# A change to a kernel

A Trainium2 kernel in raw Bass. Each change is traced through the code before it is run; then its result is given, and at the end why.

## The inputs

From the reference program:

~~~python
D_MODEL = 1024
BATCH = 1
SEQ = 256
DEPTH = 2
SC_WIDTH = D_MODEL // 2
SC_KERNEL = 3
MLA_HEADS = 8
MLA_NOPE = 64
MLA_ROPE = 32
MLA_V = 64
MLA_Q_RANK = 384
MLA_KV_RANK = 256
ROPE_BASE = 10000.0
Q_BLOCK = 128
IN_COLS = 3 * SC_WIDTH + MLA_Q_RANK + MLA_KV_RANK + MLA_ROPE
MIX_WIDTH = SC_WIDTH + MLA_HEADS * MLA_V
CONF_KERNEL = 31
CONF_WIDTH = D_MODEL
D_FF = 4 * D_MODEL
N_EVEN = (DEPTH + 1) // 2
N_ODD = DEPTH // 2
EPS = 1e-6
DEPTH_2 = 1
HEAD_DIM = 64
ROPE_THETA = 10000.0
NORM_EPS = 1e-6
NEG_INF = -1e30
DIFF_HEADS = 4
DIFF_V_DIM = 2 * HEAD_DIM
DIFF_WIDTH = DIFF_HEADS * DIFF_V_DIM
NSA_HEADS = 8
NSA_KV_GROUPS = 2
NSA_HEADS_PER_GROUP = NSA_HEADS // NSA_KV_GROUPS
NSA_WIDTH = NSA_HEADS * HEAD_DIM
KV_COLS = NSA_KV_GROUPS * HEAD_DIM
CMP_BLOCK = 32
CMP_STRIDE = 16
CMP_HIDDEN = 4 * HEAD_DIM
SLC_BLOCK = 64
SLC_TOPK = 16
WINDOW = 512
NSA_Q_BLOCK = 64
N_BRANCHES = 3
MIX_WIDTH_2 = DIFF_WIDTH + NSA_WIDTH
_drawn_inputs = setup_inputs
def setup_inputs(seed=0):
    out = dict(first_inputs(seed))
    for name, value in second_inputs(seed + 1).items():
        if name != "x":
            out[name + "_2"] = value
    return out
def setup_inputs(seed=0):
    import zlib
    import numpy as np
    out = dict(_drawn_inputs(seed))
    spreads = {}
    factors = {'even_q_norm': 8.0,
     'even_kv_norm': 7.534,
     'odd_b_pw1': 3.904,
     'odd_ln_b': 4.138,
     'lambda_q1_2': 200.0,
     'lambda_q2_2': 8.0,
     'lambda_k2_2': 8.0,
     'diff_subln_2': 3.244,
     'k_cmp_pos_2': 64.0,
     'v_cmp_pos_2': 4.585,
     'ffn_post_norm_2': 3.014,
     'lambda_k1_2': 8.0,
     'k_cmp_w1_2': 5.223,
     'k_cmp_w2_2': 5.025}
    for name, (base, spread) in spreads.items():
        noise = np.random.default_rng([zlib.crc32(name.encode()), seed]).standard_normal(out[name].shape)
        drawn = base * np.exp(spread * noise) if base else spread * noise
        out[name] = jnp.asarray(drawn.astype(out[name].dtype))
    for name, factor in factors.items():
        out[name] = (out[name] * factor).astype(out[name].dtype)
    return out
~~~

## The kernel

This version passes the check below. Parts that the changes do not touch are left out, as marked.

~~~python
from contextlib import ExitStack
import numpy as np
import concourse.bass as bass
# ... lines 4 to 9 stand in the diff
AX = mybir.AxisListType.X
ds = bass.ds
P = 128
T = 256
M = T // P
D = 1024
KD = D // P
# ... lines 17 to 23 left out
MLP_BLOCKS = 4096 // 512
# ... lines 25 to 30 left out
PE_TAPS = [(4, t) for t in range(SHARED_TAPS)] + [(c, t) for c in (5, 6, 7) for t in range(31)]
# ... lines 32 to 37 left out
PIECE = 2048
RING = 4
FF_RING = 3
C_ID, C_CAUSAL = 0, 128
# ... lines 42 to 68 left out
FIRST = {}
_n = 0
for _name, _count in STAGES:
    FIRST[_name] = _n
# ... lines 73 to 76 left out
class Steps:
    def __init__(self, eng, sem):
        self.eng, self.sem, self.count, self.turn, self.per = eng, sem, 0, None, 0
    def link(self, ins):
        self.count += 1
        ins.then_inc(self.sem, 1)
        self.eng.wait_ge(self.sem, self.count if self.turn is None else self.turn * self.per + self.count)
# ... lines 84 to 89 left out
def two_blocks(nc, a, out):
    with ExitStack() as ctx:
        def sb(name, shape, dt=F32):
            return ctx.enter_context(nc.sbuf_tensor(name, shape, dt))
        sems = {}
        def S(name):
            if name not in sems:
                sems[name] = ctx.enter_context(nc.semaphore(name))
            return sems[name]
        raw = [sb(f"raw{i}", [P, PIECE]) for i in range(RING)]
        w_hi = [sb(f"w_hi{i}", [P, PIECE], F32R) for i in range(RING)]
        w_lo = [sb(f"w_lo{i}", [P, PIECE], F32R) for i in range(RING)]
        x = sb("x_res", [P, M, D])
        act_hl = sb("act_hl", [P, KD, 2 * T], F32R)
# ... lines 104 to 113 left out
        ident = cst[:, C_ID:C_ID + P]
        causal = cst[:, C_CAUSAL:C_CAUSAL + P]
# ... lines 116 to 169 left out
        hce = nrm[0:30, 1, 0:512].rearrange("p (a n) -> p a n", a=2)
        hid = nrm[0:30, 1, 512:1024].rearrange("p (a n) -> p a n", a=2)
        kcT = nrm[:, 0, 896:926]
        w2k = sb("w2k", [P, 2, 2, HD])
        w2v = sb("w2v", [P, 2, HD])
        gates = sb("gates", [P, M, 24])
# ... lines 176 to 181 stand in the diff
        junk = AR(0, M, D)
        ss = st[:, 0:2]
        rstd = st[:, 2:4]
        mhalf = st[:, 4:12]
        ss4, rs4 = st[:, 12:16], st[:, 16:20]
        mv = st[:, 20:24].rearrange("p (m c) -> p m c", m=2)
# ... lines 188 to 208 left out
        ps = ctx.enter_context(nc.psum_tensor("ps", [P, 8, 512], F32))
        ACC, UP = 0, 4
        TURN_BANK = (ACC, ACC, ACC, ACC, UP, ACC)
        def tall_out(bank, m, width=1024):
            return ps[:, bank + 2 * m:bank + 2 * m + 2, :].rearrange("p b n -> p (b n)")[:, 0:width]
        def turned(bank, k0, n):
            v = ps[:, bank:bank + 4, :].rearrange("p b (h t) -> p (b h) t", h=2)
            return v[:, k0:k0 + n, :]
        def turned_tile(bank, m, j):
            return ps[:, bank + 2 * m + j, :].rearrange("p (k t) -> p k t", k=4)
# ... lines 219 to 227 left out
        w_in_2, w_out_2 = view_k(a["w_in_2"][0]), view_k(a["w_out_2"][0])
# ... lines 229 to 273 left out
        with nc.Block() as block:
# ... lines 275 to 378 left out
            def _(gp):
                me = Steps(gp, S("pool_step"))
                cursor = [0]
                def hi(n):
                    gp.wait_ge(S(f"landed{slot_of(n)}"), landed_at(n))
                    if n >= back(n):
                        gp.wait_ge(S("pe_piece"), n - back(n) + 1)
                    w = width_of(n)
                    gp.tensor_scalar(w_hi[slot_of(n)][:, 0:w], raw[slot_of(n)][:, 0:w], 1.0, 0.0,
                                     ALU.mult, ALU.add).then_inc(S("w_hi"), 1)
                def hi_until(n):
                    while cursor[0] <= min(n, N_PIECES - 1):
                        hi(cursor[0])
                        cursor[0] += 1
                def hi_in_loop(n, turn, per):
                    each = landed_at(n + per) - landed_at(n)
                    gp.wait_ge(S(f"landed{slot_of(n)}"), turn * each + landed_at(n))
                    gp.wait_ge(S("pe_piece"), turn * per + (n - back(n) + 1))
                    gp.sem_inc(S("pool_turn"), 1)
                    gp.tensor_scalar(w_hi[slot_of(n)][:, :], raw[slot_of(n)][:, :], 1.0, 0.0,
                                     ALU.mult, ALU.add).then_inc(S("w_hi"), 1)
                def rsqrt(dst, src, parts, sem):
                    for c0, c1, scale in parts:
                        me.link(gp.tensor_scalar(src[:, c0:c1], src[:, c0:c1], scale, EPS, ALU.mult, ALU.add))
                    n = parts[-1][1]
                    gp.tensor_tensor(dst[:, 0:n], src[:, 0:n], mhalf[:, 0:n], ALU.pow).then_inc(sem, 1)
                me.link(gp.memset(mhalf, -0.5))
                gp.memset(ones[:, :], 1.0).then_inc(S("ones"), 1)
                squares = [0]
                def row_rsqrt(dst, sums, m):
                    squares[0] += 2
                    gp.wait_ge(S("ssq"), squares[0])
                    h = sums[:, 2 * m:2 * m + 1]
                    me.link(gp.tensor_scalar(h, h, sums[:, 2 * m + 1:2 * m + 2], EPS, ALU.add, ALU.add))
                    gp.tensor_tensor(dst[:, m:m + 1], h, mhalf[:, 0:1], ALU.pow).then_inc(S("rstd"), 1)
# ... lines 414 to 430 stand in the diff
                hi_until(FIRST["w_in_conv"] + 2)
                gp.wait_ge(S("lat_ssq"), 4)
                rsqrt(rs4, ss4, [(0, 2, 1.0 / QR), (2, 4, 1.0 / KVR)], S("lat_rstd"))
                def mlp(n0, s):
                    hi_until(n0 + 3)
                    with gp.Fori(0, MLP_BLOCKS - 1) as i:
# ... lines 437 to 443 left out
                def convolve(n, c=POOL_TILE):
                    for t in range(taps[0], min(taps[0] + n, TAPS)):
                        src, w = upad[:, c, t:t + T], dwcol(t, c)
                        if t == 0:
                            gp.wait_ge(S("u"), POOL_TILE // 2 + 1)
                            me.link(gp.tensor_scalar(cv[:, POOL_TILE, :], src, w, vcol("b_dw", POOL_TILE),
                                                     ALU.mult, ALU.add))
                        else:
                            me.link(gp.tensor_scalar(tap, src, w, 0.0, ALU.mult, ALU.add))
                            me.link(gp.tensor_tensor(cv[:, c, :], cv[:, c, :], tap, ALU.add))
                    taps[0] = min(taps[0] + n, TAPS)
                hi_until(FIRST["pw1"] + 6)
                for n in range(FIRST["pw1"] + 7, FIRST["pw2"] + 4):
                    convolve(2)
                    hi_until(n)
                convolve(TAPS)
                gp.wait_ge(S("conv_early"), 1)
                taps[0] = EARLY_TAPS
                convolve(TAPS, DVE_TILES[0])
                gp.sem_inc(S("conv_pool"), 1)
                for m in range(M):
                    gp.wait_ge(S("ln_stats"), m + 1)
                    me.link(gp.tensor_scalar(ss[:, m:m + 1], mv[:, m, 1:2], EPS, None, ALU.add))
                    gp.tensor_tensor(rstd[:, m:m + 1], ss[:, m:m + 1], mhalf[:, 0:1], ALU.pow)\
# ... lines 468 to 470 left out
                hi_until(FIRST["w_out_2"] + 3)
                gp.wait_ge(S("diff_ssq"), 1)
# ... lines 473 to 475 left out
                with gp.Fori(0, FF_BLOCKS - 2) as i:
                    for j in range(3):
# ... lines 478 to 480 left out
                        gp.wait_ge(S(f"landed{slot_of(q)}"), i * each + base)
                        gp.wait_ge(S("pe_piece"), i * 3 + (q - FF_RING + 1))
                        gp.sem_inc(S("pool_turn"), 1)
# ... lines 484 to 490 left out
            def _(dve):
# ... lines 492 to 500 left out
                def lo_until(n):
                    while cursor[0] <= min(n, N_PIECES - 1):
                        lo(cursor[0])
                        cursor[0] += 1
# ... lines 505 to 516 left out
                def piece_done(n, turn=0, per=0):
                    dve.wait_ge(S("pe_piece"), turn * per + n + 1)
                def act_lo(src, k0, n, count, scale=1.0):
                    dve.wait_ge(S("act_hi"), count)
                    dst, high = act_hl[:, k0:k0 + n, T:2 * T], act_hl[:, k0:k0 + n, 0:T].bitcast(F32)
# ... lines 522 to 525 left out
                norms, rsts, outs, ssqs = [0], [0], [0], [0]
# ... lines 527 to 530 left out
                half = (slice(0, 512), slice(512, D))
                def gain_half(m, h):
                    return tt(nrm[:, m, half[h]], tall_out(ACC, m)[:, half[h]], gain[norms[0] % 4][:, half[h]], ALU.mult)
                def post_gain(m, h=None):
                    if m == 0:
                        g = norms[0]
                        dve.wait_ge(S("tile_out"), outs[0] + 1)
                        dve.wait_ge(S(f"gain{g % 4}"), 16 * (g // 4 + 1))
                        outs[0] += 1
# ... lines 540 to 545 left out
                def post_add(m):
                    next_rstd()
                    for h in half:
                        stt(x[:, m, h], nrm[:, m, h], rs_post[:, m:m + 1], x[:, m, h], ALU.mult, ALU.add)\
                            .then_inc(S("x_new"), 1)
                def pre_tile(m, g):
# ... lines 552 to 555 left out
                    for h in half:
                        stt(nrm[:, m, h], x[:, m, h], rs_pre[:, m:m + 1], gain[g % 4][:, h], ALU.mult, ALU.mult)\
                            .then_inc(S("normed"), 1)
                def low_tile(m, bank, halves=(0, 1)):
                    for j in halves:
                        his[0] += 1
                        dve.wait_ge(S("act_hi"), his[0])
                        k = slice(4 * j, 4 * j + 4)
                        tt(act_hl[:, k, T + m * P:T + (m + 1) * P], turned_tile(bank, m, j),
                           act_hl[:, k, m * P:(m + 1) * P].bitcast(F32), ALU.subtract).then_inc(S("act_lo"), 1)
                def boundary(s, last):
                    g = norms[0]
                    lo_until(last + 1)
# ... lines 569 to 578 stand in the diff
                        lo_until(last + 3)
                    pre_tile(1, g + 1)
                    if s == 4:
                        lo_until(last + 4)
                    else:
                        lo_half(last + 2, 0)
                    low_tile(1, TURN_BANK[s])
                    if s != 4:
                        lo_half(last + 2, 1)
                    norms[0] += 2
                    dve.sem_inc(S("gain_used"), 2)
                def rope(dst, src, cos, sin, ta, tb, half):
                    idx = (slice(None),) * (len(dst.shape) - 1)
                    first, second = idx + (slice(0, half),), idx + (slice(half, 2 * half),)
                    link(tt(ta, src, cos, ALU.mult))
                    link(tt(tb[first], src[second], sin[first], ALU.mult))
                    link(tt(tb[second], src[first], sin[second], ALU.mult))
# ... lines 596 to 599 left out
                lo_until(1)
                low_tile(1, ACC)
                norms[0] = 1
                dve.sem_inc(S("gain_used"), 1)
# ... lines 604 to 608 left out
                lo_until(3)
# ... lines 610 to 614 left out
                for i, quarter in enumerate((0.25, 0.0)):
                    turns = rt[:, 2 + i:3 + i, 0:32].rearrange("p o (m f) -> p (o m) f", m=2)
                    red = rt[:, 4 + i:5 + i, 0:32].rearrange("p o (m f) -> p (o m) f", m=2)
                    link(tsc(turns, ang, 1.0 / (2 * float(np.pi)), quarter, ALU.mult, ALU.add))
                    link(tsc(turns, turns, ROUND, -ROUND, ALU.add, ALU.add))
                    link(stt(red, turns, -TWO_PI[0], ang, ALU.mult, ALU.add))
                    link(stt(red, turns, -TWO_PI[1], red, ALU.mult, ALU.add))
                    link(stt(red, turns, -TWO_PI[2], red, ALU.mult, ALU.add))
# ... lines 623 to 625 left out
                link(dve.tensor_copy(cs1[:, 0, :, 16:32], cs1[:, 0, :, 0:16]))
                link(tsc(cs1[:, 1, :, 0:16], cs1[:, 1, :, 16:32], -1.0, None, ALU.mult))
                link(stt(rt[:, 6:8, :].rearrange("p a b -> p (a b)"), bc[:, 768:832], 1.0, bc[:, 832:896],
                         ALU.mult, ALU.mult, accum_out=lam4[:, 0:1]))
                stt(rt[:, 6:8, :].rearrange("p a b -> p (a b)"), bc[:, 896:960], 1.0, bc[:, 960:1024],
                    ALU.mult, ALU.mult, accum_out=lam4[:, 1:2]).then_inc(S("lam_sums"), 1)
# ... lines 632 to 637 stand in the diff
                    return ps[:, bank:bank + 4, 0:T]
                def wide_sum(b, dst):
                    lo_until(W_IN_WIDE[b] + 4)
                    dve.wait_ge(S("half_copied"), b + 1)
                    return tt(dst, halves(UP), ctmp, ALU.add)
                wide_sum(0, gate_b).then_inc(S("wide_read"), 1)
                lo_until(FIRST["w_in_conv"] + 2)
# ... lines 645 to 656 left out
                for i, (k, n) in enumerate(((0, 2), (2, 2), (4, 1))):
# ... lines 658 to 662 left out
                dve.sem_inc(S("wide_read"), 1)
# ... lines 664 to 674 left out
                for t in range(3):
                    if t == 2:
                        lo_until(FIRST["w_ukv"])
# ... lines 678 to 686 left out
                for j in range(4):
                    dve.wait_ge(S("k_turned"), j + 1)
                    dve.tensor_copy(kT1[0:QKD, 2 * j:2 * j + 2, :],
                                    ps[0:QKD, UP + j, :].rearrange("p (h t) -> p h t", h=2)).then_inc(S("kT"), 1)
# ... lines 691 to 761 left out
                for b in range(4):
# ... lines 763 to 770 left out
                    bank = (UP, ACC)[b % 2]
# ... lines 772 to 781 left out
                dve.sem_inc(S("conv_early"), 1)
# ... lines 783 to 796 left out
                for m in range(M):
                    dve.wait_ge(S("ln_rstd"), m + 1)
                    tsc(nrm[:, m, :], tall_out(ACC, m), mv[:, m, 0:1], rstd[:, m:m + 1], ALU.subtract, ALU.mult)\
                        .then_inc(S("normed"), 1)
# ... lines 801 to 825 left out
                dve.sem_inc(S("roped"), 1)
# ... lines 827 to 847 left out
                dve.sem_inc(S("flat"), 1)
# ... lines 849 to 862 left out
                dve.sem_inc(S("roped"), 1)
                for m in range(M):
# ... lines 865 to 870 left out
                    dve.sem_inc(S("nq_roped"), 1)
# ... lines 872 to 920 left out
                def compressed_kv():
                    dve.wait_ge(S("cmp_kv"), 1)
                    tsc(kcT, ps[:, UP + 2, 0:30], 0.5, None, ALU.mult).then_inc(S("kcT"), 1)
# ... lines 924 to 958 left out
                for t in range(HEADS + 2):
                    if t == DH + 1:
                        dve.wait_ge(S("pcm_turned"), 1)
                        dve.tensor_copy(pcT, ps[:, UP, 0:256]).then_inc(S("pcT"), 1)
# ... lines 963 to 998 left out
                def silu_gate(i):
                    for j in range(2):
                        dve.wait_ge(S("ff_half"), 2 * i + j + 1)
                        dst = (gsum, usum)[j]
                        tt(dst, ps[:, UP + 2 * j:UP + 2 * j + 2, 0:T], htmp[:, 2 * j:2 * j + 2, :], ALU.add)\
# ... lines 1004 to 1011 left out
                lo_until(f0 + 2)
                silu_gate(0)
                lo_until(f0 + 3)
# ... lines 1015 to 1024 left out
                lo_until(N_PIECES - 2)
                silu_gate(FF_BLOCKS - 1)
                ff_lo(FF_BLOCKS - 1, act_hl)
                lo_until(N_PIECES)
# ... lines 1029 to 1035 left out
            def _(act):
# ... lines 1037 to 1039 left out
                def small(dst, src, sem="small"):
                    act.dma_start(dst, src).then_inc(S(sem), 16)
                small(gain[0][:, :], a["sandwich_gains"][0, 0, :].partition_broadcast(P), "gain0")
                small(cst[:, 0:P], a["shape_constants"][:, 0:P], "cst_in")
                his = [0]
                def piece_done(n, turn=0, per=0):
                    act.wait_ge(S("pe_piece"), turn * per + n + 1)
                def act_high(src, k0, n, scale=1.0):
                    f(act_hl[:, k0:k0 + n, 0:T], src, ACT.Copy, scale=scale).then_inc(S("act_hi"), 1)
                turns, outs = [0], [0]
                def square(m, src, total, at=0):
                    f(junk[:, m, at:at + src.shape[1]], src, ACT.Square, scale=1.0 / D ** 0.5, accum_out=total)\
                        .then_inc(S("ssq"), 1)
                def post_square(m, h, last):
                    if m == 0 and h == 0:
                        outs[0] += 1
                        act.wait_ge(S("tile_out"), outs[0])
                    elif m == 0:
                        act.wait_ge(S("gained"), outs[0])
                    elif h == 0:
                        act.wait_ge(S("half_out"), outs[0])
                    else:
                        piece_done(last)
                    square(m, tall_out(ACC, m)[:, 512 * h:512 * h + 512], ssh[:, 2 * m + h:2 * m + h + 1], 512 * h)
                def x_square(m, h):
                    square(m, x[:, m, 512 * h:512 * h + 512], ssx[:, 2 * m + h:2 * m + h + 1], 512 * h)
                def high_tile(m, bank, halves=(0, 1)):
                    for j in halves:
                        turns[0] += 1
                        act.wait_ge(S("turned"), turns[0])
                        f(act_hl[:, 4 * j:4 * j + 4, m * P:(m + 1) * P], turned_tile(bank, m, j), ACT.Copy)\
                            .then_inc(S("act_hi"), 1)
                def boundary(s, last):
                    post_square(0, 0, last)
                    post_square(0, 1, last)
# ... lines 1075 to 1077 left out
                    post_square(1, 0, last)
                    high_tile(0, TURN_BANK[s])
                    post_square(1, 1, last)
# ... lines 1081 to 1083 left out
                    high_tile(1, TURN_BANK[s])
                def high_of_turned(bank, pairs):
                    for j in range(pairs):
                        turns[0] += 1
                        act.wait_ge(S("turned"), turns[0])
                        act_high(turned(bank, 2 * j, 2), 2 * j, 2)
# ... lines 1090 to 1102 left out
                def wide_half(b):
# ... lines 1104 to 1106 left out
                    f(ctmp, ps[:, UP:UP + 4, T:2 * T], ACT.Copy).then_inc(S("half_copied"), 1)
                wide_half(0)
                piece_done(FIRST["w_in_conv"] - 1)
                for c0, c1, i in ((0, QR, 0), (QR, QR + KVR, 2)):
# ... lines 1111 to 1131 left out
                def pair_out(h, sem, bank, k0):
# ... lines 1133 to 1192 left out
                for b in range(4):
# ... lines 1194 to 1199 left out
                    bank = (UP, ACC)[b % 2]
                    f(ptmp, ps[:, bank:bank + 4, T:2 * T], ACT.Copy).then_inc(S("pw_half"), 1)
# ... lines 1202 to 1209 left out
                for q, c in enumerate((4, 5, 6, 7)):
# ... lines 1211 to 1215 left out
                    f(cv[:, c, :], ps[:, UP + q, 0:T], ACT.Identity, bias=vcol("b_dw", c)).then_inc(S("conv_act"), 1)
# ... lines 1217 to 1219 left out
                for k in range(KD):
                    act.wait_ge(S("turned"), turns[0] + k // 2 + 1)
# ... lines 1222 to 1324 left out
                ff_hi(FF_BLOCKS - 1, act_hl)
# ... lines 1326 to 1329 left out
            def _(pe):
                def mm(o, l, r, start, stop):
                    return pe.matmul(o, l, r, start=start, stop=stop, skip_group_check=True)
                def turn(o, src):
                    return pe.transpose(o, src, ident[0:src.shape[0], 0:src.shape[0]])
                def arrived(n, turn_=0, per=0):
                    pe.wait_ge(S("w_split"), turn_ * per + n + 1)
                def pv_hl(tile, n):
                    return tile[slot_of(n)][:, :].rearrange("p (k n) -> p k n", k=4)
                def piece_of(tile, n):
                    return tile[slot_of(n)][:, :].rearrange("p (k n) -> p k n", k=8)
                def wide(n, bank, lhs_k0, moving, first, last, k, cols, turn_=0, per=0, read=None, out=False):
                    arrived(n, turn_, per)
                    wh = w_hi[slot_of(n)][:, 0:k * cols].rearrange("p (k n) -> p k n", k=k)
                    wl = w_lo[slot_of(n)][:, 0:k * cols].rearrange("p (k n) -> p k n", k=k)
                    width = moving.shape[2]
                    for c in range(cols // P):
                        if read and c % 2 == 0:
                            pe.wait_ge(S(read[0]), read[1 + c // 2])
                        for kk in range(k):
                            act_k = moving[:, lhs_k0 + kk, :]
                            s = slice(c * P, (c + 1) * P)
                            mm(ps[:, bank + c, 0:width], wh[:, kk, s], act_k, first and kk == 0, False)
                            ins = mm(ps[:, bank + c, 0:width // 2], wl[:, kk, s], act_k[:, 0:width // 2],
                                     False, last and kk == k - 1)
                        if out and c == 1:
                            ins.then_inc(S("front_out"), 1)
                    ins.then_inc(S("pe_piece"), 1)
                def tall(n, bank, lhs, lhs_k0, first, last, k, cols, turn_=0, per=0, tiles=range(M), free=True, half=None):
                    arrived(n, turn_, per)
                    wh = w_hi[slot_of(n)][:, 0:k * cols].rearrange("p (k n) -> p k n", k=k)
                    wl = w_lo[slot_of(n)][:, 0:k * cols].rearrange("p (k n) -> p k n", k=k)
                    for kk in range(k):
                        for m in tiles:
                            h = lhs[:, lhs_k0 + kk, m * P:(m + 1) * P]
                            l = lhs[:, lhs_k0 + kk, T + m * P:T + (m + 1) * P]
                            for part, (lt, w) in enumerate(((h, wh), (h, wl), (l, wh))):
                                for j, c0 in enumerate(range(0, cols, 512)):
                                    if half is not None and j != half:
                                        continue
                                    c1 = min(cols, c0 + 512)
                                    ins = mm(ps[:, bank + 2 * m + j, 0:c1 - c0], lt, w[:, kk, c0:c1],
                                             first and kk == 0 and part == 0, last and kk == k - 1 and part == 2)
# ... lines 1373 to 1392 stand in the diff
                        if k % 4 == 0:
                            normed[0] += 1
                            pe.wait_ge(S("normed"), normed[0])
                        ins = turn(turned_tile(bank, m, k // 4)[:, k % 4, :], nrm[:, m, k * P:(k + 1) * P])
                        if k % 4 == 3:
                            ins.then_inc(S("turned"), 1)
# ... lines 1399 to 1404 stand in the diff
                        for h in range(2):
                            need_lows(lows[0] + 2 * m + h + 1)
                            pe.wait_ge(S("w_hi"), n + h + 1)
                            wh = pv_hl(w_hi, n + h)
                            for kk in range(4):
# ... lines 1410 to 1426 stand in the diff
                    for k in range(KD):
                        for m in range(M):
                            pe.wait_ge(S("normed"), normed[0] + m + 1)
                            ins = turn(turned(bank, k, 1)[:, 0, m * P:(m + 1) * P], nrm[:, m, k * P:(k + 1) * P])
                        if k % 2:
                            ins.then_inc(S("turned"), 1)
                    normed[0] += 2
# ... lines 1434 to 1446 left out
                for j, (k, kn) in enumerate(TALL_K):
                    tall(FIRST["w_in_tall"] + j, ACC, act_hl, k, j == 0, j == 2, kn, A_COLS)
                for b in (1, 2):
                    pe.wait_ge(S("wide_read"), b)
                    for h in range(2):
                        wide(W_IN_WIDE[b] + h, UP, 4 * h, act_hl, h == 0, h == 1, 4, 512)
                    if b == 1:
                        pe.wait_ge(S("kpe"), 1)
                        for i, (k, kn) in enumerate(((0, 2), (2, 2), (4, 1))):
                            for kk in range(k, k + kn):
                                for m in range(M):
                                    pe.wait_ge(S("lat_normed"), m + 1)
                                    ins = turn(turned(ACC, kk, 1)[:, 0, m * P:(m + 1) * P],
                                               lat[:, m, kk * P:(kk + 1) * P])
                            ins.then_inc(S("lat_turned"), 1)
                for j, (k, kn) in enumerate(UQ_K):
# ... lines 1463 to 1466 left out
                tall(FIRST["w_ukv"], UP, hl2, 3, True, True, 2, 1024)
# ... lines 1468 to 1492 left out
                for t in range(NH + 2):
                    if t < NH:
# ... lines 1495 to 1498 left out
                        for m in range(M):
                            ins = mm(ps[:, t % 2, m * T:(m + 1) * T], qT[0:QKD, t, m * P:(m + 1) * P], kT1[0:QKD, t, :],
# ... lines 1501 to 1516 left out
                tall(FIRST["w_out"], ACC, act_hl, 0, True, False, 2, 1024)
                probs_times_v(NH - 1)
                tall_by_tile(FIRST["w_out"] + 1, [(act_hl, 2), (act_hl, 4), (act_hl, 6)],
                             waits=[None, ("act_lo", 9), None], turn_bank=TURN_BANK[1])
                lows[0] = 9
                def mlp(n0, s):
# ... lines 1523 to 1525 left out
                    def up(n, i, per, turn_=None):
                        free = ("hidden", 2 * blocks + 2 * i + 1, 2 * blocks + 2 * i + 2)
                        for h in range(2):
                            wide(n + h, UP, 4 * h, act_hl, h == 0, h == 1, 4, 512, i if turn_ is None else turn_, per,
                                 read=free if h == 0 else None, out=h == 1)
                    def down(n, i, per, first):
                        for h in range(2):
                            tall(n + h, ACC, hl2, 2 * h, first and h == 0, False, 2, 1024, i, per)
# ... lines 1534 to 1538 left out
                        pe.wait_ge(S("hid_lo"), 2 * i + 2 * blocks + 2)
                        down(n0 + 4, i, 4, False)
                    last = MLP_BLOCKS - 1
                    up(n0 + 2 + 4 * (last - 1), last - 1, 0, 0)
                    done = 2 * blocks + 2 * last
                    pe.wait_ge(S("hid_lo"), done)
# ... lines 1545 to 1551 stand in the diff
                    if b >= 2:
                        pe.wait_ge(S("ag"), 4 * (b - 1))
                    for h in range(2):
                        wide(FIRST["pw1"] + 2 * b + h, (UP, ACC)[b % 2], 4 * h, act_hl, h == 0, h == 1, 4, 512)
                lows[0] += 4
                pe.wait_ge(S("ag"), 12)
                for i, (c, t) in enumerate(PE_TAPS):
                    last = i + 1 == len(PE_TAPS) or PE_TAPS[i + 1][0] != c
# ... lines 1560 to 1562 left out
                    mm(ps[:, UP + c - 4, 0:T], diag[:, i % DIAGS, :], upad[:, c, t:t + T], t == 0, last)\
# ... lines 1564 to 1572 left out
                turn_normed(UP)
                pe.wait_ge(S("ones"), 1)
                pe.wait_ge(S("b_pw2"), 16)
                for m in range(M):
                    for h in range(2):
                        mm(ps[:, ACC + 2 * m + h, :], ones[:, :], brow[0:1, 512 * h:512 * h + 512], True, False)
                need_lows(lows[0] + 1)
                tall(FIRST["pw2"], ACC, act_hl, 0, False, False, 2, 1024)
                tall_by_tile(FIRST["pw2"] + 1, [(act_hl, 2), (act_hl, 4), (act_hl, 6)],
                             waits=[("act_lo", lows[0] + j) for j in (2, 3, 4)], turn_bank=TURN_BANK[3])
                lows[0] += 4
                mlp(FIRST["mlp1"], 1)
                n = FIRST["w_in_2"]
                for m in range(M):
                    if m == 1:
                        turn_m(UP, 1)
                    for j in range(4):
                        need_lows(lows[0] + 2 * m + j // 2 + 1)
                        tall(n + j, ACC, act_hl, 2 * j, j == 0, j == 3, 2, 792, tiles=(m,), free=m == 1)
                lows[0] += 4
                for j in range(4):
                    tall(n + 4 + j, UP, act_hl, 2 * j, j == 0, j == 3, 2, 1024)
# ... lines 1595 to 1602 left out
                for m in range(M):
                    pe.wait_ge(S("kT2"), 2 * m + 2)
                    for j in range(4):
                        ins = tall(n + 8 + j, ACC, act_hl, 2 * j, j == 0, j == 3, 2, 1024, tiles=(m,), free=m == 1)
# ... lines 1607 to 1610 left out
                for a_ in range(2):
                    pe.wait_ge(S("nq_roped"), a_ + 1)
                    pe.wait_ge(S("dv"), a_ + 1)
                    for h in range(2):
                        n = FIRST["cmp"] + 2 * a_ + h
                        arrived(n)
                        for kk in range(8):
                            high, low = (f2[:, 16 * a_ + 8 * h + kk, 30 * i:30 * i + 30] for i in range(2))
                            for i, (lt, w) in enumerate(((high, w_hi), (high, w_lo), (low, w_hi))):
                                ins = mm(ps[0:30, ACC + 2 * a_, 0:256], lt, piece_of(w, n)[:, kk, :],
                                         h == 0 and kk == 0 and i == 0, h == 1 and kk == 7 and i == 2)
                        ins.then_inc(S("pe_piece"), 1)
                pe.wait_ge(S("roped"), 2)
                tk = tok2.rearrange("p (m h d) -> p m h d", m=2, h=8)
                for h in range(8):
                    for m in range(M):
                        ins = turn(ps[:, UP + h // 2, (h % 2) * T + m * P:(h % 2) * T + (m + 1) * P], tk[:, m, h, :])
# ... lines 1628 to 1635 left out
                for h in range(4):
                    if h % 2 == 0:
                        pe.wait_ge(S("dqkT"), h // 2 + 1)
                    for m in range(M):
                        ins = turn(ps[:, UP + h // 2, (h % 2) * T + m * P:(h % 2) * T + (m + 1) * P],
                                   nqt[:, m, h * P:(h + 1) * P])
                    if h % 2:
                        ins.then_inc(S("nq_turned"), 1)
# ... lines 1644 to 1651 stand in the diff
                    turn(ps[:, bank, 128:256], p[:, 128:256])
# ... lines 1653 to 1658 stand in the diff
                    for j in range(2):
                        if u < DH:
                            q, key = dqkT[64 * j:64 * j + 64, u, :], dqkT[64 * j:64 * j + 64, 4 + u, :]
                        else:
                            h = u - DH
                            r = 64 * (h % 2)
                            q, key = nqT[r:r + 64, h // 2, :], kT2[r:r + 64, 1 + j, h // 4, :]
                        ins = causal_scores(2 * (u % 2) + j, q, key)
# ... lines 1667 to 1680 left out
                def out_of(u):
                    pe.wait_ge(S("att_pT"), u + 1)
                    if u < DH:
# ... lines 1684 to 1689 left out
                        mm(o[:, 0:128], pt[:, 0:128], dv[:, 0, u * P:(u + 1) * P], True, True)
                        mm(o[:, 128:256], pt[:, 128:256], dv[:, 0, u * P:(u + 1) * P], True, False)
                        ins = mm(o[:, 128:256], pt[:, 256:384], dv[:, 1, u * P:(u + 1) * P], False, True)
                    else:
# ... lines 1694 to 1700 left out
                        mm(o[:, 0:T], vsel[:, h, :], pcT, True, False)
                        for j in range(2):
                            pt = pt2[h % 2][:, j, :]
                            mm(o[:, 0:T], vsw[:, 0, j, 64 * g:64 * g + 64], pt[:, 0:256], False, False)
                            ins = mm(o[:, P:T], vsw[:, 1, j, 64 * g:64 * g + 64], pt[:, 256:384], False, j == 1)
# ... lines 1706 to 1755 left out
                tall_by_tile(FIRST["w_out_2"] + 1, [(act_hl, 2), (act_hl, 4), (act_hl, 6)],
                             waits=[None, ("act_lo", lows[0]), None], turn_bank=TURN_BANK[5])
                f0 = FIRST["ffn"]
                def gate_up(n, i, per):
                    free = ("ff_sum", 2 * i + 1, 2 * i + 2)
# ... lines 1761 to 1787 left out
~~~

## The check

Each version is built for the chip and then run in the instruction-level simulator with its race detector on. The run must end, and the outputs must be finite and agree with the reference within bounds. A version can fail by a data race, a semaphore race, a deadlock, NaN or inf, wrong values, a read of memory that it has not written, or a refusal by the build. The simulator fills memory that was never written with NaN and refuses most reads of bytes that still belong to an earlier tile.

## Change 1, to the kernel above

~~~diff
--- before.py
+++ after.py
@@ -4,6 +4,7 @@
 from concourse import mybir
 F32 = mybir.dt.float32
 F32R = mybir.dt.float32r
+BF16 = mybir.dt.bfloat16
 I32 = mybir.dt.int32
 ALU = mybir.AluOpType
 ACT = mybir.ActivationFunctionType
@@ -176,6 +177,8 @@
         cs1 = sb("cs1", [P, 2, M, ROPE])
         posi = sb("posi", [P, M], I32)
         lamn = sb("lamn", [P, 1])
+        mask_id = sb("mask_id", [P, P], BF16)
+        mask_neg = sb("mask_neg", [P, P], BF16)
         ssh = st[:, 144:148]
         ssx = st[:, 160:164]
         rs_post, rs_pre = st[:, 150:152], st[:, 152:154]
@@ -414,17 +417,21 @@
                 def boundary(s, last):
                     hi_until(last + 1)
                     row_rsqrt(rs_post, ssh, 0)
-                    row_rsqrt(rs_pre, ssx, 0)
-                    hi_until(last + 2)
                     if s == 4:
+                        hi_until(last + 2)
+                        row_rsqrt(rs_pre, ssx, 0)
                         hi_until(last + 3)
                         row_rsqrt(rs_post, ssh, 1)
                         hi_until(last + 4)
                         row_rsqrt(rs_pre, ssx, 1)
                     else:
+                        all_normed = 4 + 4 * s + (2 if s >= 3 else 0)
+                        row_rsqrt(rs_pre, ssx, 0)
+                        gp.wait_ge(S("normed"), all_normed - 2)
+                        hi_until(last + 2)
                         row_rsqrt(rs_post, ssh, 1)
                         row_rsqrt(rs_pre, ssx, 1)
-                        gp.wait_ge(S("normed"), 4 + 4 * s + (2 if s >= 3 else 0))
+                        gp.wait_ge(S("normed"), all_normed)
                         hi_until(min(last + 4, FIRST["ffn"] + 2))
                 row_rsqrt(rs_pre, ssx, 0)
                 row_rsqrt(rs_pre, ssx, 1)
@@ -569,10 +576,10 @@
                     post_gain(0)
                     post_add(0)
                     pre_tile(0, g + 1)
+                    if s == 4:
+                        lo_until(last + 2)
                     post_gain(1, 0)
                     low_tile(0, TURN_BANK[s])
-                    if s == 4:
-                        lo_until(last + 2)
                     post_gain(1, 1)
                     post_add(1)
                     if s == 4:
@@ -632,6 +639,8 @@
                 dve.wait_ge(S("lam_exp"), 1)
                 link(tt(lamn[:, :], lam4[:, 3:4], lam4[:, 2:3], ALU.subtract))
                 link(tsc(lamn[:, :], lamn[:, :], -LAM_INIT, None, ALU.add))
+                link(dve.tensor_copy(mask_id[:, :], ident))
+                dve.tensor_copy(mask_neg[:, :], causal).then_inc(S("mask"), 1)
                 link(dve.memset(cx[:, :, 0:1], 0.0))
                 link(dve.memset(cx[:, :, T + 1:T + 2], 0.0))
                 def halves(bank):
@@ -1373,20 +1382,22 @@
                     if free:
                         ins.then_inc(S("pe_piece"), 1)
                     return ins
-                def tall_by_tile(n, lhs, first=False, waits=None, turn_bank=None):
+                def tall_by_tile(n, lhs, first=False, waits=None, turn_bank=None, by_half=True):
                     for j, (src, k0) in enumerate(lhs):
                         if waits and waits[j]:
                             pe.wait_ge(S(waits[j][0]), waits[j][1])
                         ins = tall(n + j, ACC, src, k0, first and j == 0, j == len(lhs) - 1, 2, 1024, tiles=(0,), free=False)
                     ins.then_inc(S("tile_out"), 1)
-                    for h in range(2):
+                    for h in (0, 1) if by_half else (None,):
                         for j, (src, k0) in enumerate(lhs):
-                            if h == 1 and j == len(lhs) - 1 and turn_bank is not None:
+                            if h != 0 and j == len(lhs) - 1 and turn_bank is not None:
                                 turn_m(turn_bank, 0)
                             ins = tall(n + j, ACC, src, k0, first and j == 0, j == len(lhs) - 1, 2, 1024, tiles=(1,),
-                                       free=h == 1, half=h)
+                                       free=h != 0, half=h)
                         if h == 0:
                             ins.then_inc(S("half_out"), 1)
+                    if not by_half:
+                        pe.sem_inc(S("half_out"), 1)
                 normed, lows = [0], [0]
                 def turn_m(bank, m):
                     for k in range(KD):
@@ -1399,6 +1410,13 @@
                 def wide_by_tile(n, turn_bank, between=None, out=False):
                     def by_tile(v, m):
                         return v.rearrange("p (a t) -> p a t", a=2)[:, :, m * P:(m + 1) * P]
+                    def low_part(piece_, toks, cs):
+                        h, wl = piece_ - n, pv_hl(w_lo, piece_)
+                        for c in cs:
+                            for kk in range(4):
+                                ins = mm(ps[:, UP + c, toks], wl[:, kk, c * P:(c + 1) * P],
+                                         act_hl[:, 4 * h + kk, toks], False, h == 1 and kk == 3)
+                        return ins
                     for m in range(M):
                         if m == 1:
                             turn_m(turn_bank, 1)
@@ -1410,17 +1428,17 @@
                                 for c in range(4):
                                     ins = mm(by_tile(ps[:, UP + c, :], m), wh[:, kk, c * P:(c + 1) * P],
                                              by_tile(act_hl[:, 4 * h + kk, :], m), m == 0 and h == 0 and kk == 0, False)
+                        if m == 0:
+                            arrived(n)
+                            low_part(n, slice(0, P), range(4))
                     if between:
                         between()
                     arrived(n + 1)
                     for c in range(4):
-                        for h in range(2):
-                            wl = pv_hl(w_lo, n + h)
-                            for kk in range(4):
-                                ins = mm(ps[:, UP + c, 0:T], wl[:, kk, c * P:(c + 1) * P],
-                                         act_hl[:, 4 * h + kk, 0:T], False, h == 1 and kk == 3)
-                            if c == 3:
-                                ins.then_inc(S("pe_piece"), 1)
+                        low_part(n, slice(P, T), (c,))
+                        ins = low_part(n + 1, slice(0, T), (c,))
+                        if c == 3:
+                            ins.then_inc(S("pe_piece"), 2)
                         if out and c == 1:
                             ins.then_inc(S("front_out"), 1)
                 def turn_normed(bank=ACC):
@@ -1545,7 +1563,7 @@
                     tall(n0 + 4 * last, ACC, hl2, 0, False, False, 2, 1024)
                     tall_by_tile(n0 + 4 * last + 1, [(hl2, 2), (act_hl, 0), (act_hl, 2)],
                                  waits=[None, ("hid_lo", done + 1), ("hid_lo", done + 2)],
-                                 turn_bank=TURN_BANK[2 * s + 2])
+                                 turn_bank=TURN_BANK[2 * s + 2], by_half=s == 0)
                 mlp(FIRST["mlp0"], 0)
                 wide_by_tile(FIRST["pw1"], ACC)
                 for b in range(1, 4):
@@ -1644,8 +1662,9 @@
                 spans = ((0, 128), (128, 256))
                 def causal_scores(bank, q, key):
                     for m, (c0, w) in enumerate(spans):
-                        mm(ps[:, bank, c0:c0 + w], q[:, m * P:(m + 1) * P], key[:, 0:w], True, False)
-                        ins = mm(ps[:, bank, c0 + w - P:c0 + w], ident, causal, False, True)
+                        mm(ps[:, bank, c0:c0 + w], q[:, m * P:(m + 1) * P], key[:, 0:w], m == 0, False)
+                    for m, (c0, w) in enumerate(spans):
+                        ins = mm(ps[:, bank, c0 + w - P:c0 + w], mask_id[:, :], mask_neg[:, :], False, True)
                     return ins
                 def turn_probs(bank, p):
                     turn(ps[:, bank, 0:128], p[:, 0:128])
@@ -1653,6 +1672,7 @@
                     return turn(ps[:, bank, 256:384], p[:, 256:384])
                 def scores_of(u):
                     if u == 0:
+                        pe.wait_ge(S("mask"), 1)
                         pe.wait_ge(S("dqkT"), 4)
                     if u >= 2:
                         pe.wait_ge(S("att_exp"), u - 1)
~~~

### Trace

1. Hunks in diff order.
- `BF16` is added as a dtype name.
- SBUF `mask_id` and `mask_neg`, both [128,128] bf16, are added.
- Pool `boundary`: the place of `hi_until(last + 2)` moves, and a wait on `normed` is added.
- DVE `boundary`: for s == 4, `lo_until(last + 2)` moves ahead of `post_gain(1, 0)`.
- DVE set-up: two copies into the masks, with new semaphore `mask`.
- PE `tall_by_tile`: new `by_half`; when false, one pass for tile 1 and a bare `pe.sem_inc(S("half_out"), 1)`.
- PE `wide_by_tile`: helper `low_part`; part of piece n's low work moves earlier; `pe_piece` rises by 2 on one matmul.
- `mlp`: `by_half=s == 0`.
- `causal_scores`: start flags, order, bf16 mask operands.
- `scores_of`: wait on `mask`.

2. New SBUF is 256 + 256 = 512 bytes per partition, which is small. The total cannot be formed because many allocations are left out.

3. Masks. `link(dve.tensor_copy(mask_id[:, :], ident))` waits for its own completion, then the copy to `mask_neg` increments `mask` to 1. PE executes `pe.wait_ge(S("mask"), 1)` at u == 0, before any `causal_scores`, so both copies have landed. Does DVE read `ident` and `causal` after their load? `ident` has served PE transposes whose results DVE consumed in `low_tile(1, ACC)` earlier in its stream. The load of the `causal` columns, and any DVE wait for it, are in left-out lines; this stays a small open risk. Both matmul operands are bf16 SBUF tiles of 128 partitions, which is legal, and output stays in fp32 PSUM. The identity is exact, and bf16 has the exponent range for a large negative mask.

4. Score flags. For m = 0, `start` is true on columns 0:128 and clears the bits of the whole bank. For m = 1, `start` is false on 128:384. The Trainium skill's PSUM page says that a matmul without the flag overwrites where the bit is clear; columns 128:384 are clear, so old data is not added. The masks then add on 0:128 and 256:384, whose bits are set. The sums are correct, and the start for m = 0 precedes both open groups, so neither loses its partial sum.

5. Pool, s != 4. Can `gp.wait_ge(S("normed"), all_normed - 2)` block for ever? The old wait used 4, 8, 12, 18, 26 for s = 0, 1, 2, 3, 5. The new one uses 2, 6, 10, 16, 24, two half-tile increments lower. DVE reaches `pre_tile(0, g + 1)` from `post_gain(0)` and `post_add(0)`, which need `tile_out` and the two rsqrt results for tile 0; Pool has issued both before this wait. DVE needs only `lo_until(last + 1)`, fed by `hi_until(last + 1)`. Nothing there needs piece last + 2, so the wait is met.

6. Pool, s == 4. `hi_until(last + 2)` now precedes `row_rsqrt(rs_pre, ssx, 0)`. With four slots, piece last + 2 plausibly reuses the slot of last - 2, the first piece of the final `tall_by_tile`. That call handles j = 0, 1, 2 for tile 1, and `turn_m(turn_bank, 0)` stands before j = 2. Piece last - 2 is freed at j = 0 by `free=h != 0` with h = None, which is true. So Pool can pass before PE blocks on `normed`. DVE's moved `lo_until(last + 2)` comes after `pre_tile(0)`, when `hi` of that piece has already been issued. No cycle appears.

7. `wide_by_tile`. In m = 0, after both halves of the high work, `arrived(n)` asks for the low part of piece n. DVE runs `lo_until(last + 1)` at the start of `boundary`, and n is last + 1, so it arrives without PE progress. `low_part(n, slice(0, P), range(4))` reads the high half of `act_hl` for tile 0, covered by `need_lows`. Later `low_part(n, slice(P, T), (c,))` and `low_part(n + 1, slice(0, T), (c,))` fill the remainder: each token and k is added once. The start matmul for each bank UP + c is already issued. Numbers agree.

8. `ins.then_inc(S("pe_piece"), 2)` sits on the last matmul, c = 3, of piece n + 1. Formerly each piece added 1 within the same c = 3. The total is the same and both pieces are finished there. The Trainium skill's quick reference gives compute increments as 1, which leaves some doubt about an increment of 2, but the larger value itself orders nothing wrongly.

9. `tall_by_tile` with `by_half=False`, which is `mlp1`, boundary s = 4. The single pass runs j = 0, 1, then `turn_m(UP, 0)`, then j = 2 with k = 2, three parts and two column halves: 12 matmuls. The last two write banks ACC+2 = 2 and ACC+3 = 3. `tall` attaches `pe_piece` to the last matmul. Then comes `pe.sem_inc(S("half_out"), 1)`, with no PE wait between.

10. Who relies on it? ACT's `post_square(1, 0, last)` takes `elif h == 0: act.wait_ge(S("half_out"), outs[0])`, which is 5 here, and squares `tall_out(ACC, 1)[:, 0:512]`, exactly bank 2. Does another wait cover those matmuls? `piece_done(last)` is only in the later `post_square(1, 1, last)`. The earlier ACT work concerns tile 0 and x. `high_tile(0, TURN_BANK[s])` waits on `turned`, but stands after `post_square(1, 0, last)`, and those turns precede the j = 2 matmuls anyway. No printed line closes it.

11. Is the bare increment a completion signal? The Trainium skill's PSUM page says that semaphore operations run on the sequencer, which waits only for earlier instructions to be dispatched, so an increment after a matmul can fire with that matmul in flight; its rule is to attach the increment to the producing matmul, or to put it on a drain. With `by_half` true, `ins.then_inc(S("half_out"), 1)` did so. The printed Pool use `gp.sem_inc(S("conv_pool"), 1)` follows a `link`, which waits for completion; here there is no such wait.

12. Thus ACT may read bank 2 while a j = 2 matmul still writes it: an unordered PSUM read against a write. The count itself is right (fifth increment for the fifth `outs`), so neither a hang nor a semaphore mix-up follows.

13. Ranking: the `half_out` race at boundary 4 is the only fault traced to its end; the increment by 2 and the hidden load of `causal` are lesser doubts. The remaining uncertainty is whether the simulator treats the PE increment as following matmul completion. The forecast is a data race on PSUM bank ACC+2 between the last tile-1 matmuls and ACT's square.

Verdict before the run: it fails with a data race (chance of passing: 36 in 100).

### Result

The version failed with a data race.

~~~text
PsumBankConflict: PSUM bank conflict (core 0): Activation READ(ps) and the earlier PE WRITE(ps) both use PSUM bank 2, partitions 0-31, and nothing orders them: the earlier instruction is PE instruction #3099 and engine Activation is only synchronized with PE instructions through #3068.
Prior Instruction I-5743 :  PE Matmult out=[dt.float32@ps_set+1024:[[4096, 128], [1, 512]]] in=[dt.float32r@w_hi3_set+1024:[[2048, 128], [1, 512]], dt.float32r@act_hl_set+1920:[[4096, 128], [1, 128]]] start_tensor_calc=False stop_tensor_calc=True tile_size=(128, 128) tile_position=(0, 0) 
Current Instruction I-2883 : ACT Activation wait:S[half_out]>=4 out=[dt.float32@arena_set+1024:[[10752, 128], [1, 512]], dt.float32@st_set+146:[[192, 128], [1, 1]]] in=[dt.float32@ps_set+1024:[[4096, 128], [1, 512]], 0, 0.03125, 0] func=ActivationFunctionType.Square  update:S[ssq]++1
~~~

## Trying a fix

Steps 9 to 12 found it. The Activation wait `half_out>=4` belongs to the fourth `tall_by_tile`, `mlp1`, not step 10's fifth. The PE write at `ps` offset 1024 is bank 2 (#3099). The bare increment covers PE only through #3068, so it must follow the completion counted by `pe_piece`.

~~~diff
--- before.py
+++ after.py
@@ -1398,4 +1398,5 @@
                             ins.then_inc(S("half_out"), 1)
                     if not by_half:
+                        pe.wait_ge(S("pe_piece"), n + len(lhs))
                         pe.sem_inc(S("half_out"), 1)
                 normed, lows = [0], [0]
~~~

The last matmul of piece `n + 2` raises `pe_piece` to `n + 3`, the count that `piece_done(last)` also awaits, so `half_out` then follows every tile 1 write in banks 2 and 3. Every increment needed is already issued by PE, so the wait cannot block. It relies on a bare increment passing on its engine's completed waits. The matmuls that read the bf16 masks and the remaining boundary are later code, where a hidden second fault remains possible. Chance of passing: 82 in 100.

The patched version passed the check.

The pass confirms that the added wait orders the write before the Activation read, and shows no second fault; the patched version was not run on a chip. The patch cures the fault and keeps the single pass. PE now waits for its last matmuls, but any correct order holds it back here: ACT's `high_tile(0, TURN_BANK[s])` follows `post_square(1, 0, last)`, and by its name the left-out `need_lows` makes the `w_in_2` matmuls of tile 0 wait for the lows made after it. Having ACT call `piece_done(last)` at this boundary would order ACT's read as well; whether it would also order DVE's read of bank 2 in `post_gain(1, 0)` rests on left-out lines.

## Why change 1 failed

The rule is on the Trainium skill's PSUM page: an increment that only the sequencer executes waits for dispatch, while one attached to a matmul fires on its completion. Before the change, `ins.then_inc(S("half_out"), 1)` on the last matmul of the h == 0 pass protected bank 2. A chip is exposed too: that page says such an overlap raises `PSUM_COLLISION` and spoils the read; not run.

The trace in hindsight. The forecast was right. Steps 9 to 11 decided it, with the pair of accesses and the rule, apart from one count.

Step 10, "which is 5 here", is false: the printed calls run `w_out`, `mlp0`, `pw2`, `mlp1`, so the count is 4. Step 12, "fifth increment for the fifth `outs`", is false likewise: fourth for fourth. Step 5 also lists a wait for s = 0, but `outs` rises once per boundary, and a count of 4 at s == 4 leaves no boundary for s = 0.

Step 3 rested partly on the left-out load of `causal`, and step 6 on a plausible slot reuse. The patched version keeps the masks, the score flags, the moved splits and the `pe_piece` increment of 2, so the simulator accepts them together; a chip was not run. The doubt in step 13 about how the PE increment is treated is settled for the simulator.

To carry over. When merging two matmul passes leaves a semaphore to be raised by a bare `sem_inc` on PE, check that the count still hangs on the completion of the matmul whose bank the waiter reads; a correct total does not show completion.
